# A change to a kernel

A Trainium2 kernel in Tile. Each change is traced through the code before it is run; then its result is given, and at the end why.

## The inputs

From the reference program:

~~~python
D_MODEL = 1024
BATCH = 1
SEQ = 1024
DEPTH = 1
GRID_W = 64
CTX_LEN = 256
GLA_HEADS = 4
GLA_DK = 64
GLA_DV = 128
GLA_WIDTH = GLA_HEADS * GLA_DV
GATE_RANK = 16
GATE_NORMALIZER = 16.0
CHUNK = 64
POOL_WINDOWS = (2, 4, 8, 16)
POOL_GROUP = 128
POOL_WIDTH = POOL_GROUP * len(POOL_WINDOWS)
MIX_WIDTH = GLA_WIDTH + POOL_WIDTH
Q_COLS = GLA_HEADS * GLA_DK
K_COLS = GLA_HEADS * GLA_DK
V_COLS = GLA_WIDTH
G_COLS = GLA_WIDTH
A_COLS = 2 * GATE_RANK
P_COLS = POOL_WIDTH
OFF_K = Q_COLS
OFF_V = OFF_K + K_COLS
OFF_G = OFF_V + V_COLS
OFF_A = OFF_G + G_COLS
OFF_P = OFF_A + A_COLS
IN_COLS = OFF_P + P_COLS
N_GROUPS = 4
EXPERTS_PER_GROUP = 8
N_EXPERTS = N_GROUPS * EXPERTS_PER_GROUP
TOP_K_INNER = 2
D_EXPERT = 256
EPS = 1e-6
kernel_name = "hybrid_gla_pool_hmoe_prefix_dit"
_drawn_inputs = setup_inputs
def setup_inputs(seed: int = 0) -> dict:
    key = jax.random.key(seed)
    ks = jax.random.split(key, 24)
    f32 = jnp.float32
    def nrm(k, shape, s):
        return jax.random.normal(k, shape, f32) * s
    D = D_MODEL
    return {
        "x": nrm(ks[0], (BATCH, SEQ, D), 1.0),
        "c": nrm(ks[1], (BATCH, D), 1.0),
        "ctx": nrm(ks[2], (BATCH, CTX_LEN, D), 1.0),
        "c_ctx": nrm(ks[3], (D,), 1.0),
        "w_ada": nrm(ks[4], (DEPTH, D, 6 * D), D ** -0.5),
        "b_ada": nrm(ks[5], (DEPTH, 6 * D), 0.02),
        "norm1_g": 1.0 + nrm(ks[6], (DEPTH, D), 0.02),
        "w_in": nrm(ks[7], (DEPTH, D, IN_COLS), D ** -0.5),
        "w_decay": nrm(ks[8], (DEPTH, 2, GATE_RANK, GLA_HEADS * GLA_DK), GATE_RANK ** -0.5),
        "b_decay": nrm(ks[9], (DEPTH, 2, GLA_HEADS * GLA_DK), 0.1),
        "gla_norm_g": 1.0 + nrm(ks[10], (DEPTH, GLA_DV), 0.02),
        "w_pool": nrm(ks[11], (DEPTH, len(POOL_WINDOWS), POOL_GROUP, POOL_GROUP), POOL_GROUP ** -0.5),
        "pool_scale": 1.0 + nrm(ks[12], (DEPTH, POOL_WIDTH), 0.02),
        "w_out": nrm(ks[13], (DEPTH, MIX_WIDTH, D), MIX_WIDTH ** -0.5),
        "norm2_g": 1.0 + nrm(ks[14], (DEPTH, D), 0.02),
        "w_router_group": nrm(ks[15], (DEPTH, D, N_GROUPS), D ** -0.5),
        "w_router_expert": nrm(ks[16], (DEPTH, D, N_EXPERTS), D ** -0.5),
        "w_expert_in": nrm(ks[17], (DEPTH, N_EXPERTS, D, 2 * D_EXPERT), D ** -0.5),
        "w_expert_out": nrm(ks[18], (DEPTH, N_EXPERTS, D_EXPERT, D), D_EXPERT ** -0.5),
        "final_norm_g": 1.0 + nrm(ks[19], (D,), 0.02),
    }
def setup_inputs(seed=0):
    import zlib
    import numpy as np
    out = dict(_drawn_inputs(seed))
    spreads = {}
    factors = {}
    for name, (base, spread) in spreads.items():
        noise = np.random.default_rng([zlib.crc32(name.encode()), seed]).standard_normal(out[name].shape)
        drawn = base * np.exp(spread * noise) if base else spread * noise
        out[name] = __import__('jax').numpy.asarray(drawn.astype(out[name].dtype))
    for name, factor in factors.items():
        out[name] = (out[name] * factor).astype(out[name].dtype)
    return out
~~~

## The kernel

This version passes the check below. Parts that the changes do not touch are left out, as marked.

~~~python
import itertools
from contextlib import ExitStack
import concourse.bass as bass
import concourse.tile as tile
from concourse import mybir
from concourse.bass import ds
from concourse._compat import with_exitstack
F32 = mybir.dt.float32
F32R = mybir.dt.float32r
BF = mybir.dt.bfloat16
I32 = mybir.dt.int32
U32 = mybir.dt.uint32
AF = mybir.ActivationFunctionType
OP = mybir.AluOpType
AX = mybir.AxisListType
PSUM = bass.MemoryType.PSUM
DRAM = bass.MemoryType.DRAM
P = 128
D = 1024
NT = 8
NCT = 2
H = 4
E = 32
EPS = 1e-6
NX = 28
NS = 6
ND = E - NS
NP = NS // 2
N3 = 2
NQ = N3 + 4
NU = NP + NQ + ND - 2 * NQ - N3
CAPS = [64] * NS + [32] * 5 + [48] * 3 + [64] * 6 + [80] * 2 + [96] * 3 + [128] * 5 + [256] * 2
NDB = 2
C_B, C_A, C_1 = NS + N3, NS + N3 + NQ, NS + N3 + 2 * NQ
PLACES = [*range(NS), *range(NS + 1, NS + 2 * N3, 2), *range(NS, NS + 2 * N3, 2), *range(NS + 2 * N3, C_A),
          *range(C_1 - 1, C_A - 1, -1), *range(C_1, E)]
ORDER = [*range(NP), 9, 3, 10, 11, 5, 12, 6, 13, 14, 4, 15, 16, 7, 19, 17, 20, 18, 8]
N_W1 = 7
NXB = 2
BIG = 1.0e6
O_ID, O_MF, O_MB, O_CF, O_CB, O_DM, O_LE = (128 * j for j in range(7))
O_IND = 896
O_S2 = 898
O_TRI = 900
O_IO = 1028
O_I8 = 1156
O_TOK = 1164
O_RK = 1165
O_CP = O_RK + E
O_X = O_CP + E
N_CST = O_X + NX
def constants():
    import numpy as np
    s = np.arange(P)[:, None]
    t = np.arange(P)[None, :]
    c = np.zeros((P, N_CST), np.float32)
    half = P // 2
    c[:, O_ID:O_ID + P] = s == t
    c[:, O_MF:O_MF + P] = ((s <= t).astype(np.float32) - (s < half)) / 16.0
    c[:, O_MB:O_MB + P] = ((s >= t).astype(np.float32) - (s >= half)) / 16.0
    c[:, O_CF:O_CF + P] = (s > t) / 16.0
    c[:, O_CB:O_CB + P] = (s < t) / 16.0
    c[:, O_DM:O_DM + P] = 1.0 + (s == t)
    c[:, O_LE:O_LE + P] = s <= t
    c[:, O_IO:O_IO + P] = t
    c[:, O_TRI:O_TRI + P] = s < t
    c[:half, O_IND] = 1.0 / 16.0
    c[half:, O_IND + 1] = 1.0 / 16.0
    for j in range(4):
        c[32 * j, O_S2] = 1.0
        c[32 * j + 1, O_S2 + 1] = 1.0
    c[:, O_I8:O_I8 + 8] = np.arange(8)[None, :] - 1000.0
    c[:, O_TOK] = np.arange(P) + 1.0
    c[:, O_RK:O_RK + E] = PLACES
    c[:, O_CP:O_CP + E] = [CAPS[r] for r in PLACES]
    c[:, O_X:O_X + NX] = np.arange(NX)[None, :]
    inv = np.zeros((4, 16, 64), np.float32)
    for g, w in enumerate((2, 4, 8, 16)):
        lo = w // 2
        hi = w - 1 - lo
        cnt = []
        for n in (16, 64):
            i = np.arange(n)
            cnt.append(np.clip(i + hi + 1, 0, n) - np.clip(i - lo, 0, n))
        inv[g] = 1.0 / (cnt[0][:, None] * cnt[1][None, :]).astype(np.float32)
    return c, inv.reshape(4, 1024)
def row_bcast(ap_row, n, parts=P):
    return bass.AP(tensor=ap_row.tensor, offset=ap_row.offset, ap=[[0, parts], [1, n]])
@with_exitstack
def hybrid_layer(ctx, tc, x, c, ctx_in, c_ctx, w_ada, b_ada, norm1_g, w_in, w_decay, b_decay, gla_norm_g,
                 w_pool, pool_scale, w_out, norm2_g, w_rg, w_re, w_e_in, w_e_out, final_g, cst_d, inv_d, out):
    nc = tc.nc
    ve, sc, gp, te, sy = nc.vector, nc.scalar, nc.gpsimd, nc.tensor, nc.sync
    x = x[0]
    ctx_in = ctx_in[0]
    w_ada = w_ada[0]
    b_ada = b_ada[0]
    w_in = w_in[0]
    w_out = w_out[0]
    w_e_in = w_e_in[0]
    w_e_out = w_e_out[0]
    out = out[0]
    const = ctx.enter_context(tc.tile_pool(name="const", bufs=1))
    dram = ctx.enter_context(tc.tile_pool(name="scratch", bufs=1, space=DRAM))
    kvb_d = [dram.tile([P, 1280], F32, name=f"kvb_d{i}") for i in range(NT)]
    g_d = [dram.tile([P, 512], F32, name=f"g_d{i}") for i in range(NT)]
    mod_d = dram.tile([4096], F32, name="mod_d")
    h2_d = dram.tile([D, D], F32, name="h2_d")
    x2_d = dram.tile([D, D], F32, name="x2_d")
    tab_d = dram.tile([P, NX, 4], I32, name="tab_d")
    ident = const.tile([P, P], F32, name="ident")
    mhalf = const.tile([P, 8], F32, name="mhalf")
    phe = ExitStack()
    early = phe.enter_context(tc.tile_pool(name="early", bufs=1, side="right"))
    cse = early.tile([P, O_TRI - O_MF], F32, name="cse")
    mask_f, mask_b, ctx_f, ctx_b, dmask, mle = (cse[:, o - O_MF:o - O_MF + P] for o in
                                                (O_MF, O_MB, O_CF, O_CB, O_DM, O_LE))
    mle = mle.bitcast(I32)
    ind = cse[:, O_IND - O_MF:O_IND - O_MF + 2]
    phx = ExitStack()
    phr = ExitStack()
    rowp = phr.enter_context(tc.tile_pool(name="rowp", bufs=1, side="right"))
    xp = phx.enter_context(tc.tile_pool(name="xp", bufs=4, side="right"))
    cc = xp.tile([16, P], F32, name="cc", bufs=1)
    vec = xp.tile([28, P], F32, name="vec", bufs=1)
    cT = early.tile([P, 8, 32], F32, name="cT")
    Acol = early.tile([P, 2, 8], F32, name="Acol")
    Scol = early.tile([P, 2, 8], F32, name="Scol")
    vcol = early.tile([P, 28], F32, name="vcol")
    n1col, pscol, shcol, sccol = vcol[:, 0:8], vcol[:, 8:12], vcol[:, 12:20], vcol[:, 20:28]
    sel2 = early.tile([P, 2], F32, name="sel2")
    gnb = early.tile([P, P], F32, name="gnb")
# ... lines 133 to 139 left out
    def rms_rstd(dst, ss, n, width):
        ve.tensor_scalar(dst, ss, 1.0 / width, EPS, op0=OP.mult, op1=OP.add)
        gp.tensor_tensor(dst, dst, mhalf[:, :n], OP.pow)
    def split(hi, lo, src, en=ve):
        sc.activation(hi, src, AF.Copy)
        en.tensor_tensor(lo, src, hi.bitcast(F32), OP.subtract)
    ps = ctx.enter_context(tc.tile_pool(name="ps", bufs=1, space=PSUM))
    turn = {}
    def bank(*banks):
        turn[banks] = (turn.get(banks, -1) + 1) % len(banks)
        b = banks[turn[banks]]
        return ps.tile([P, 512], F32, name=f"bank{b}", tag=f"bank{b}")
    mixp = ExitStack()
    mp = mixp.enter_context(tc.tile_pool(name="mixp", bufs=1))
    mix = mp.tile([P, NT, 8, P], F32, name="mix")
    flat = mix.rearrange("p i k n -> p (i k n)")
    pcol = [flat[:, (4 + g) * D:(5 + g) * D] for g in range(4)]
    ph1 = ExitStack()
    main = ph1.enter_context(tc.tile_pool(name="main", bufs=1))
    wst = main
    hall = main.tile([P, 8, 1280], F32, name="hall")
    def load_split(pool, cols, tag, kper=2, w=w_in, bufs=4):
        n = sum(b - a for a, b in cols)
        his, los = [], []
        def step(kk):
            raw = wst.tile([P, 1024], F32, name="wraw", tag="wraw", bufs=2)[:, 0:kper * n]
# ... lines 166 to 171 left out
            hi = pool.tile([P, kper, n], F32R, name=tag + "h", tag=tag + "h", bufs=bufs)
            lo = pool.tile([P, kper, n], F32R, name=tag + "l", tag=tag + "l", bufs=bufs)
# ... lines 174 to 178 left out
    def tile_split(i, en=ve):
        hh = wst.tile([P, 8, P], F32R, name="hh", bufs=2)
        hl = wst.tile([P, 8, P], F32R, name="hl", bufs=2)
        split(hh, hl, hall[:, :, i * P:(i + 1) * P], en)
        return hh, hl
    def tokproj(dst, hs, w, ks=range(8)):
        (ah, al), (bh, bl) = hs, w
        for k in ks:
            te.matmul(dst, lhsT=ah[:, k], rhs=bh[k], start=(k == 0), stop=False)
            te.matmul(dst, lhsT=ah[:, k], rhs=bl[k], start=False, stop=False)
            te.matmul(dst, lhsT=al[:, k], rhs=bh[k], start=False, stop=(k == 7))
    arow = [None]
    def ada_row(b, g, k):
        if k == 0:
            bg = rowp.tile([P, 256], F32, name="bg", bufs=1)
# ... lines 194 to 197 left out
        wt = rowp.tile([P, D], F32, name="wat", bufs=3)
# ... lines 199 to 205 left out
    with tc.tile_pool(name="pp", bufs=2) as pp, \
# ... lines 207 to 209 left out
        def x_load(i):
            xs = xts[i] = xp.tile([P, D], F32, name="xs")
            sy.dma_start(xs, x[i * P:(i + 1) * P] if i < NT else ctx_in[(i - NT) * P:(i - NT + 1) * P])
        rs = {}
        def x_sq(i):
            junk = xp.tile([P, D], BF, name="junk", bufs=1)
            ss = xp.tile([P, 1], F32, name="ss")
            sc.activation(junk, xts[i], AF.Square, accum_out=ss)
            rs[i] = xp.tile([P, 1], F32, name="rstd")
            rms_rstd(rs[i], ss, 1, float(D))
        def x_scale(i):
            ve.tensor_scalar(xts[i], xts[i], rs[i], None, op0=OP.mult)
# ... lines 222 to 234 left out
        def ada_load(kp):
            raw = wraw[kp] = wst.tile([P, 2, 512], F32, name="wraw", tag="wraw", bufs=2)
            sy.dma_start(raw, w_in[kp * 256:(kp + 1) * 256, 1568:2080].rearrange("(k p) n -> p k n", p=P))
            wa[kp] = []
            for kk in range(2):
                for s in range(2):
                    n = 4 * kp + 2 * kk + s
                    t = (rowp.tile([P, D], F32, name="wat", bufs=3) if n % 7 < 3 else
                         xp.tile([P, D], F32, name="wa", bufs=4)).rearrange("p (k n) -> p k n", n=256)
                    sy.dma_start(t, w_ada[kk * 512:(kk + 1) * 512, s * D + kp * 256:s * D + (kp + 1) * 256]
                                 .rearrange("(k p) n -> p k n", p=P))
                    wa[kp].append(t)
        ada = {}
        def ada_cols(kp):
            acc = bank(6)
            for kk in range(2):
                for s in range(2):
                    for j in range(4):
                        te.matmul(acc[32 * j:32 * j + 32, 256 * s:256 * s + 256], lhsT=cT[:, 4 * kk + j, :],
                                  rhs=wa[kp][2 * kk + s][:, j], start=(kk + s == 0), stop=(kk + s == 2))
            r = ada[kp] = xp.tile([P, 512], F32, name="adar", bufs=2)
            ve.tensor_copy(r, acc)
        def ada_T(kp):
            r = ada[kp]
            m = bank(7)
            for s in range(4):
                te.matmul(m[:, 2 * s:2 * s + 2], lhsT=r[:, s * P:(s + 1) * P], rhs=sel2, start=True, stop=True)
            for u in range(2):
                k = 2 * kp + u
                ve.tensor_scalar(Scol[:, :, k], m[:, 2 * u:2 * u + 2], shcol[:, k:k + 1], None, op0=OP.add)
                ve.tensor_scalar(Acol[:, :, k], m[:, 4 + 2 * u:6 + 2 * u], sccol[:, k:k + 1], n1col[:, k:k + 1],
                                 op0=OP.add, op1=OP.mult)
        def wp_split(kp):
            hi = pp.tile([P, 2, 512], F32R, name="wph", bufs=4)
            lo = pp.tile([P, 2, 512], F32R, name="wpl", bufs=4)
            split(hi, lo, wraw[kp])
            for j in range(2):
                wph[2 * kp + j] = hi[:, j]
                wpl[2 * kp + j] = lo[:, j]
        def affine(en, k, lo, hi, t):
            en.tensor_scalar(hall[:, k, lo:hi], hall[:, k, lo:hi], Acol[:, t, k:k + 1], Scol[:, t, k:k + 1],
                             op0=OP.mult, op1=OP.add)
        ph_ = {}
        def prep(half, k, first=True):
            if first:
                affine(ve, k, half * 512, half * 512 + 512, 0)
            hh = pp.tile([P, 512], F32R, name="phh", bufs=3)
            hl = pp.tile([P, 512], F32R, name="phl", bufs=3)
            split(hh, hl, hall[:, k, half * 512:(half + 1) * 512])
            ph_[half, k] = hh, hl
        def pool_mm(acc, half, k, gs):
            hh, hl = ph_[half, k]
            for g in gs:
                cs = slice(g * P, (g + 1) * P)
                te.matmul(acc[g], lhsT=wph[k][:, cs], rhs=hh, start=(k == 0), stop=False)
                te.matmul(acc[g], lhsT=wpl[k][:, cs], rhs=hh, start=False, stop=False)
            for g in gs:
                cs = slice(g * P, (g + 1) * P)
                te.matmul(acc[g], lhsT=wph[k][:, cs], rhs=hl, start=False, stop=(k == 7))
        def pool_out(acc, half, gs):
            for g in gs:
                dst = pcol[g][:, half * 512:(half + 1) * 512]
                if g % 2:
                    ve.tensor_copy(dst, acc[g])
                else:
                    sc.activation(dst, acc[g], AF.Copy)
# ... lines 301 to 318 left out
        ve.tensor_scalar(sccol, sccol, 1.0, None, op0=OP.add)
# ... lines 320 to 356 left out
        def row_step():
            n = next(rows_)
            ada_row(6 + n // 8, 2 + n // 8, n % 8)
        prep(1, 0)
# ... lines 361 to 404 left out
        gpool = phg.enter_context(tc.tile_pool(name="gp", bufs=2, side="right"))
# ... lines 406 to 418 left out
    def pool_group(g):
# ... lines 420 to 423 left out
        inv = kvw.tile([P, D], F32, name="inv")
# ... lines 425 to 430 left out
        bufs = [b, a]
# ... lines 432 to 460 left out
    kvw = phw.enter_context(tc.tile_pool(name="kvw", bufs=1))
    for g in range(4):
        pool_group(g)
    wdec = kvw.tile([33, H, 2, 64], F32, name="wdec")
# ... lines 465 to 468 left out
    aexts = [kvw.tile([P, 33], F32, name=f"aext{j}") for j in range(2)]
# ... lines 470 to 473 left out
    for i in range(NT):
# ... lines 475 to 477 left out
        gs = gpool.tile([P, 512], F32, name="gs")
# ... lines 479 to 488 left out
    smain = phs.enter_context(tc.tile_pool(name="smain", bufs=1, side="right"))
    St = smain.tile([P, 2, H, P], F32, name="St")
    wpg = smain.tile([P, 4, P], F32, name="wpg")
    rows = smain.tile([24, P], F32, name="rows")
    sy.dma_start(wpg, w_pool[0].rearrange("g c d -> c g d"))
    sy.dma_start(rows[0:8], mod_d[D:2 * D].rearrange("(k p) -> k p", p=P))
    sy.dma_start(rows[8:16], mod_d[2 * D:3 * D].rearrange("(k p) -> k p", p=P))
    sy.dma_start(rows[16:24], norm2_g.rearrange("b (k p) -> (b k) p", p=P))
    X = smain.tile([P, NT + NCT, 3, H], F32, name="X")
    dS = smain.tile([P, NT + NCT, H, P], F32, name="dS")
    def hview(ap):
        return ap.rearrange("p (h r d) -> p h r d", h=H, r=2)
    def dir_bcast(ap):
        return ap.rearrange("p (h d) -> p h d", h=H)[:, :, None, :].to_broadcast([P, H, 2, 64])
    def state_step(lo, n, i, prev, last):
        q = slice(lo, lo + 64)
        nxt = St[q, n % 2]
        if not last:
            for h in range(H):
                ve.scalar_tensor_tensor(nxt[:, h], prev[:, h], X[q, i, 2, h:h + 1], dS[q, i, h],
                                        op0=OP.mult, op1=OP.add)
        if i < NT:
            ve.tensor_tensor(dS[q, i], prev, X[q, i, 0, :][:, :, None].to_broadcast([64, H, P]), OP.mult)
        return nxt
    with tc.tile_pool(name="kv", bufs=2) as kv:
# ... lines 514 to 516 left out
        def k_proj(n, ks):
            if ks[0] == 0:
                st[n] = dict(hs=tile_split(order[n]), pk=bank(2, 3))
            tokproj(st[n]["pk"][:, 0:288], st[n]["hs"], wka, ks)
        def v_proj(n, ks):
            if ks[0] == 0:
                st[n]["pv"] = bank(6, 4)
            tokproj(st[n]["pv"], st[n]["hs"], wv, ks)
        def decay_in(n):
            s = st[n]
            kvb = s["kvb"] = kv.tile([P, 1280], F32, name="kvb")
            aext = aexts[n % 2]
            ve.tensor_copy(aext[:, 0:32], s["pk"][:, 256:288])
            sc.activation(kvb[:, 512:768], s["pk"][:, 0:256], AF.Copy)
            pa = bank(5)
            te.transpose(pa[0:33, 0:P], aext, ident)
            aT = s["aT"] = kv.tile([33, P], F32, name="aT")
            ve.tensor_copy(aT, pa[0:33, 0:P])
        def decay(n):
            s = st[n]
            pz = bank(0)
            te.matmul(pz, lhsT=s["aT"], rhs=wdec.rearrange("r h d k -> r (h d k)"), start=True, stop=True)
            t1 = s["t1"] = kv.tile([P, 512], F32, name="t1")
            la = s["la"] = kv.tile([P, 512], F32, name="la")
            sc.activation(t1, pz, AF.Abs)
            sc.activation(t1, t1, AF.Exp, scale=-1.0)
            sc.activation(t1, t1, AF.Ln, bias=1.0)
            ve.scalar_tensor_tensor(la, pz, 0.0, t1, op0=OP.min, op1=OP.subtract)
# ... lines 545 to 580 left out
        def q_proj(i):
            hs = tile_split(i)
            pq = bank(2, 3)
            tokproj(pq[:, 0:256], hs, wq)
            sc.activation(hall[:, i, D:], pq[:, 0:256], AF.Copy, scale=0.125)
        def v_out(n):
            s = st[n]
            sc.activation(s["kvb"][:, 768:1280], s["pv"], AF.Copy)
            if order[n] < NT:
                sy.dma_start(kvb_d[order[n]], s["kvb"])
# ... lines 591 to 623 left out
    wop = ph1.enter_context(tc.tile_pool(name="wop", bufs=1))
    wo, wo_steps = load_split(wop, [(0, 512)], "wo", w=w_out)
    hflat = hall.rearrange("p i n -> p (i n)")
    hslab = [hflat[:, j * D:(j + 1) * D] for j in range(10)]
    gta, shm, scm = hslab[0:3]
    rp = ExitStack()
    rc = rp.enter_context(tc.tile_pool(name="rc", bufs=1))
    wr = rc.tile([P, 8, 36], F32, name="wr")
    sy.dma_start(wr[:, :, 0:4], w_rg[0].rearrange("(k p) n -> p k n", p=P))
    sy.dma_start(wr[:, :, 4:36], w_re[0].rearrange("(k p) n -> p k n", p=P))
    tri = rc.tile([P, P], BF, name="tri")
    ones = rc.tile([P, P], BF, name="ones")
    gp.dma_start(tri, cst_d[:, O_TRI:O_TRI + P])
    gp.memset(ones, 1.0)
    csl = rc.tile([P, N_CST - O_IO], F32, name="csl")
# ... lines 639 to 641 left out
    bias = rc.tile([P, 36], F32, name="bias")
    lga = rc.tile([P, NT, 36], F32, name="lga")
    ss0 = rc.tile([P, NT], F32, name="ss0")
    def logit_part(src):
        pt = bank(6, 4, 5)
        for j in range(4):
            te.transpose(pt[:, j * P:(j + 1) * P], src[:, j * P:(j + 1) * P], ident)
        return pt
    def logit_mm(b, xT):
        pl = bank(3)[:, 0:36]
        for j in range(4):
            te.matmul(pl, lhsT=xT[:, j], rhs=wr[:, 4 * b + j], start=(j == 0), stop=(j == 3))
        return pl
    def out_proj(i, w):
        hh = wst.tile([P, 8, P], F32R, name="hh", bufs=2)
        hl = wst.tile([P, 8, P], F32R, name="hl", bufs=2)
        src = mix[:, i]
        sc.activation(hh, src, AF.Copy)
        (gp if i and w is not wo else ve).tensor_tensor(hl, src, hh.bitcast(F32), OP.subtract)
        return bank(2) if w is wo else bank(0, 2), (hh, hl)
    with tc.tile_pool(name="qp", bufs=2) as qp:
        wbs = qp.tile([P, 36], F32, name="wbs", bufs=1)
        onef = qp.tile([P, P], F32, name="onef", bufs=1)
        gp.memset(onef, 1.0)
        def pool_mix(half):
            po = [bank(0, 1, 7, 6) for g in range(4)]
            for g in range(4):
                te.matmul(po[g], lhsT=wpg[:, g], rhs=pcol[g][:, half * 512:(half + 1) * 512], start=True, stop=True)
            for g in range(4):
                sc.activation(mix[:, 4 * half:4 * half + 4, 4 + g], po[g].rearrange("p (i n) -> p i n", i=4), AF.Copy,
                              scale=pscol[:, g:g + 1])
        def router_cols():
            pt = bank(6, 4, 5)
            te.transpose(pt[:, 0:24], rows, ident[:24, :24])
            col = qp.tile([P, 24], F32, name="col", bufs=1)
            ve.tensor_copy(col, pt[:, 0:24])
            ve.scalar_tensor_tensor(col[:, 8:16], col[:, 8:16], 1.0, col[:, 16:24], op0=OP.add, op1=OP.mult)
            wb = qp.tile([P, 8, 36], F32, name="wb", bufs=1)
            ve.tensor_tensor(wb, wr, col[:, 0:8][:, :, None].to_broadcast([P, 8, 36]), OP.mult)
            ve.tensor_tensor(wr, wr, col[:, 8:16][:, :, None].to_broadcast([P, 8, 36]), OP.mult)
            ve.tensor_reduce(wbs, wb.rearrange("p k n -> p n k"), AX.X, OP.add)
        def router_bias():
            pb = bank(6, 4, 5)
            te.matmul(pb[:, 0:36], lhsT=onef, rhs=wbs, start=True, stop=True)
            ve.tensor_copy(bias, pb[:, 0:36])
        at = {}
        def qk_rows(i):
# ... lines 689 to 691 left out
            vb = qp.tile([P, 256], F32, name="vb", bufs=3)
            sy.dma_start(vb, kvb_d[i][:, D:])
            s["v"] = [kvb[:, 768:896], kvb[:, 896:1024], vb[:, 0:P], vb[:, P:]]
            s["g"] = qp.tile([P, 512], F32, name="gs2")
            sy.dma_start(s["g"], g_d[i])
            kb = s["kb"] = qp.tile([P, 512], F32, name="kb")
# ... lines 698 to 702 left out
        def qk_T(i):
            s = at[i]
            s["q"] = qp.tile([P, 512], F32, name="qbT", bufs=3)
            s["k"] = qp.tile([P, 512], F32, name="kbT")
            for dst, src in ((s["q"], s["qb"]), (s["k"], s["kb"])):
                pt = bank(6, 4, 5)
                for h in range(H):
                    te.transpose(pt[:, h * P:(h + 1) * P], src[:, h * P:(h + 1) * P], ident)
                if src is s["qb"]:
                    sc.activation(dst, pt, AF.Copy)
                else:
                    ve.tensor_copy(dst, pt)
        def scores(i):
            s = at[i]
            pf, pbk = bank(0), bank(1)
            for d, dst in ((1, pbk), (0, pf)):
                for h in range(H):
                    te.matmul(dst[:, h * P:(h + 1) * P], lhsT=s["k"][64 * d:64 * d + 64, h * P:(h + 1) * P],
                              rhs=s["q"][64 * d:64 * d + 64, h * P:(h + 1) * P], start=True, stop=True)
            am = s["a"] = qp.tile([P, H, P], F32, name="am", bufs=1)
            sc.activation(am.rearrange("p h t -> p (h t)"), pbk, AF.Copy)
            ve.copy_predicated(am, mle[:, None, :].to_broadcast([P, H, P]), pf.rearrange("p (h t) -> p h t", h=H))
            (ve if i < 2 else gp).tensor_tensor(am, am, dmask[:, None, :].to_broadcast([P, H, P]), OP.mult)
        def mix_heads(i):
# ... lines 727 to 732 left out
            og = s["o"] = qp.tile([P, H, P], F32, name="og", bufs=1)
            sc.activation(og.rearrange("p h t -> p (h t)"), po, AF.Square)
            ss = qp.tile([P, H], F32, name="oss")
# ... lines 736 to 739 left out
        def mix_out(i):
            pt = bank(6, 4, 5)
            for h in range(H):
                te.transpose(pt[:, h * P:(h + 1) * P], at[i]["o"][:, h], ident)
            sc.activation(mix[:, i, 0:4], pt.rearrange("p (h t) -> p h t", h=H), AF.Copy)
        def out0(i):
            ts_ = slice(i * P, (i + 1) * P)
            xr = qp.tile([P, 512], F32, name="xr")
            sy.dma_start(xr, x[ts_, 0:512])
            po, hs = out_proj(i, wo)
            tokproj(po, hs, wo)
            x2 = at[i]["x2"] = qp.tile([P, 512], F32, name="x2h")
            ve.tensor_tensor(x2, po, gta[:, 0:512], OP.mult)
            ve.tensor_tensor(x2, x2, xr, OP.add)
            sy.dma_start(x2_d[ts_, 0:512], x2)
            sc.activation(xr, x2, AF.Square, accum_out=ss0[:, i:i + 1])
        def logit0(i):
            pt = logit_part(at[i]["x2"])
            xT = qp.tile([P, 4, P], F32, name="xT")
            sc.activation(xT, pt.rearrange("p (j t) -> p j t", j=4), AF.Copy)
            at[i]["xT"] = xT
        def logit0_mm(i):
            sc.activation(lga[:, i], logit_mm(0, at[i]["xT"]), AF.Copy)
        with tc.manual_schedule(engines={mybir.EngineType.PE}):
# ... lines 764 to 769 left out
            for n in range(NT + 6):
# ... lines 771 to 776 left out
                if n == 6:
                    sc.dma_start(shm, row_bcast(mod_d[D:2 * D], D))
                    sc.dma_start(scm, row_bcast(mod_d[2 * D:3 * D], D))
                    for b in range(2):
                        ns = slice(b * 512, (b + 1) * 512)
                        n2b = qp.tile([P, 512], F32, name="xr")
# ... lines 783 to 789 left out
    late = ctx.enter_context(tc.tile_pool(name="late", bufs=1, side="right"))
    idx = late.tile([P, E], I32, name="idx")
    wtab = late.tile([P, NU], F32, name="wtab")
    idx_x = late.tile([P, NX], I32, name="idx_x")
    wtab_x = late.tile([P, NX], F32, name="wtab_x")
    eid_x = late.tile([P, NX], I32, name="eid_x")
    nxm = late.tile([P, 1], I32, name="nxm")
    one = late
    w1p = ctx.enter_context(tc.tile_pool(name="w1p", bufs=1, side="right"))
    rt = ctx.enter_context(tc.tile_pool(name="rt", bufs=1, side="right"))
    ohall = one.tile([P, NT, 2, E], F32, name="ohall")
    ohb = one.tile([P, NT, E], BF, name="ohb")
    wgt = one.tile([P, NT, 2], F32, name="wgt")
    posall = one.tile([P, NT, 2], F32, name="posall")
    tok = one.tile([P, NT], F32, name="tok")
    rst = one.tile([P, NT], F32, name="rst")
# ... lines 806 to 808 left out
    op = ph2.enter_context(tc.tile_pool(name="op", bufs=2))
    x2b = [op.tile([P, D], F32, name=f"x2b{j}", bufs=1) for j in range(3)]
    h2b = [op.tile([P, D], F32, name=f"h2b{j}", bufs=1) for j in range(2)]
    xTb = [op.tile([P, 4, P], F32, name=f"xTb{j}", bufs=1) for j in range(2)]
    tsum = bank(7)
    def onehot(dst, val, top, m, n):
        t = rt.tile([P, m, 8], F32, name="oh_t", tag="oh_t")[:, :, 0:n]
        for i in range(m):
            ve.scalar_tensor_tensor(t[:, i], val[:, i], top[:, i], i8[:, 0:n], op0=OP.is_ge, op1=OP.mult)
        mn = rt.tile([P, m, 1], F32, name="oh_m", tag="oh_m")
        ve.tensor_reduce(mn[:, :, 0], t, AX.X, OP.min)
        ve.tensor_tensor(dst, i8[:, None, 0:n].to_broadcast([P, m, n]), mn.to_broadcast([P, m, n]), OP.is_equal)
    def route(a, b):
        m = b - a
        rs = slice(a, b)
        def tl(name, *shape):
            return rt.tile([P, m, *shape], F32, name=name, tag=name)
        lg = lga[:, rs]
        gm = tl("gm", 1)
        ve.tensor_reduce(gm[:, :, 0], lg[:, :, 0:4], AX.X, OP.max)
        eg = tl("eg", 4)
        ve.tensor_tensor(eg, lg[:, :, 0:4], gm.to_broadcast([P, m, 4]), OP.subtract)
        sc.activation(eg, eg, AF.Exp)
        G = tl("G", 4)
        onehot(G, lg[:, :, 0:4], gm, m, 4)
        gsel = tl("gsel", 4, 8)
        ve.tensor_tensor(gsel, lg[:, :, 4:36].rearrange("p i (g e) -> p i g e", g=4),
                         G[:, :, :, None].to_broadcast([P, m, 4, 8]), OP.mult)
        s8 = tl("s8", 8)
        ve.tensor_reduce(s8, gsel.rearrange("p i g e -> p i e g"), AX.X, OP.add)
        top = tl("top", 8)
        for i in range(m):
            ve.max(top[:, i], s8[:, i])
        yield
        O = tl("O", 2, 8)
        e2 = tl("e2", 1)
        ve.tensor_tensor(e2, top[:, :, 1:2], top[:, :, 0:1], OP.subtract)
        sc.activation(e2, e2, AF.Exp)
        onehot(O[:, :, 0], s8, top[:, :, 0:1], m, 8)
        s8b = tl("s8b", 8)
        ve.scalar_tensor_tensor(s8b, O[:, :, 0], -3.0e38, s8, op0=OP.mult, op1=OP.add)
        onehot(O[:, :, 1], s8b, top[:, :, 1:2], m, 8)
        for ch in range(2):
            ve.tensor_tensor(ohall[:, rs, ch].rearrange("p i (g e) -> p i g e", g=4),
                             G[:, :, :, None].to_broadcast([P, m, 4, 8]),
                             O[:, :, ch][:, :, None, :].to_broadcast([P, m, 4, 8]), OP.mult)
        ve.tensor_tensor(ohb[:, rs], ohall[:, rs, 0], ohall[:, rs, 1], OP.add)
        den = tl("den", 1)
        ve.tensor_reduce(den[:, :, 0], eg, AX.X, OP.add)
        ve.scalar_tensor_tensor(den, e2, 1.0, den, op0=OP.add, op1=OP.mult)
        ve.reciprocal(wgt[:, rs, 0:1], den)
        ve.tensor_tensor(wgt[:, rs, 1:2], wgt[:, rs, 0:1], e2, OP.mult)
    def counts(a, b):
        pcum = bank(1)[:, 0:(b - a) * E].rearrange("p (i e) -> p i e", e=E)
        for i in range(a, b):
            for j in range(i):
                te.matmul(pcum[:, i - a], lhsT=ones, rhs=ohb[:, j], start=(j == 0), stop=False)
            te.matmul(pcum[:, i - a], lhsT=tri, rhs=ohb[:, i], start=(i == 0), stop=True)
        return pcum
    def place(a, b, pcum):
        m = b - a
        rs = slice(a, b)
        en = ve if b == NT else gp
        jk = rt.tile([P, m, 2, E], F32, name="jk", tag="jk")
        V = rt.tile([P, m, 2, 2, E], F32, name="V", tag="V")
        en.tensor_tensor(V[:, :, :, 0], ohall[:, rs],
                         tok[:, rs, None, None].to_broadcast([P, m, 2, E]), OP.mult)
        en.tensor_tensor(V[:, :, :, 1], ohall[:, rs], wgt[:, rs, :, None].to_broadcast([P, m, 2, E]), OP.mult)
        ve.tensor_tensor(jk, ohall[:, rs], pcum[:, :, None, :].to_broadcast([P, m, 2, E]), OP.mult)
        ve.tensor_reduce(posall[:, rs], jk, AX.X, OP.add)
        S = rt.tile([P, m, 2, P], F32, name="S", tag="S")
        for i in range(a, b):
            for ch in range(2):
                ve.tensor_scalar(S[:, i - a, ch], iota, posall[:, i, ch:ch + 1], None, op0=OP.is_equal)
        return V, S
    def tables(a, b, V, S):
        for i in range(a, b):
            for ch in range(2):
                te.matmul(tsum[:, 0:2 * E], lhsT=S[:, i - a, ch], rhs=V[:, i - a, ch].rearrange("p a e -> p (a e)"),
                          start=(i == 0 and ch == 0), stop=(i == NT - 1 and ch == 1))
    def finish_idx(ix, tokens):
        ve.tensor_scalar(ix, tokens, BIG, None, op0=OP.add)
    wo2, wo2_steps = load_split(wop, [(512, 1024)], "wo", w=w_out)
    def slab(pool, tag, bufs=1):
        return pool.tile([P, D], F32, name=tag, tag=tag, bufs=bufs)
    slabs = hslab[3:10] + [slab(w1p, f"wx{j}") for j in range(N_W1)] + [slab(wst, "wraw", 2) for j in range(2)]
    slabs += [mix[:, j].rearrange("p k n -> p (k n)") for j in range(NT)] + hslab[0:3]
    slabs += [slab(wst, "hl", 2) for j in range(2)]
    ring = [0]
    def wslab(src):
        t = slabs[ring[0] % len(slabs)]
        ring[0] += 1
        for h in range(2):
            half = src[h * P:(h + 1) * P] if src.shape[0] > P else src[:, h * 512:(h + 1) * 512]
            sy.dma_start(t[:, h * 512:(h + 1) * 512], half)
        return t
    def expert_slab(e, j):
        src = w_e_in if j < 4 else w_e_out
        src = src[e] if isinstance(e, int) else src[ds(e, 1), :, :].rearrange("a k n -> (a k) n")
        n = 256 if j < 4 else P
        return wslab(src[(j % 4) * n:(j % 4 + 1) * n])
    po1, x1, h1 = {}, {}, {}
    def out1_in(i):
        ts_ = slice(i * P, (i + 1) * P)
        xr = x1[i] = op.tile([P, 512], F32, name="xr")
        sy.dma_start(xr, x[ts_, 512:1024])
        sy.dma_start(x2b[i % 3][:, 0:512], x2_d[ts_, 0:512])
        po1[i], h1[i] = out_proj(i, wo2)
    def out1_x2(i):
        x2 = x2b[i % 3]
        ve.tensor_tensor(x2[:, 512:], po1[i], gta[:, 512:], OP.mult)
        ve.tensor_tensor(x2[:, 512:], x2[:, 512:], x1[i], OP.add)
        sy.dma_start(x2_d[i * P:(i + 1) * P, 512:], x2[:, 512:])
        sc.activation(h2b[i % 2][:, 512:], x2[:, 512:], AF.Square, accum_out=rst[:, i:i + 1])
    def out1_rstd(i):
        ss = rst[:, i:i + 1]
        ve.tensor_tensor(ss, ss, ss0[:, i:i + 1], OP.add)
        rms_rstd(ss, ss, 1, float(D))
    def out1_h2(i):
        h2 = h2b[i % 2]
        ve.scalar_tensor_tensor(lga[:, i], lga[:, i], rst[:, i:i + 1], bias, op0=OP.mult, op1=OP.add)
        if i == NT - 1:
            sc.activation(h2, x2b[i % 3], AF.Copy, scale=rst[:, i:i + 1])
            gp.tensor_tensor(h2, h2, scm, OP.mult)
        else:
            ve.scalar_tensor_tensor(h2, x2b[i % 3], rst[:, i:i + 1], scm, op0=OP.mult, op1=OP.mult)
        gp.tensor_tensor(h2, h2, shm, OP.add)
        sy.dma_start(h2_d[i * P:(i + 1) * P], h2)
    def logit1(i):
        pt = logit_part(x2b[i % 3][:, 512:])
        sc.activation(xTb[i % 2], pt.rearrange("p (j t) -> p j t", j=4), AF.Copy)
    def logit1_mm(i):
        pl = logit_mm(1, xTb[i % 2])
        ve.scalar_tensor_tensor(lga[:, i], pl, rst[:, i:i + 1], lga[:, i], op0=OP.mult, op1=OP.add)
    with tc.manual_schedule(engines={mybir.EngineType.PE, mybir.EngineType.DVE}):
        out1_in(0)
        for f in wo2_steps:
            f()
        rA, rB, rC = route(0, 3), route(3, 5), route(5, 8)
        group = None
        for n in range(NT):
            if n + 1 < NT:
                out1_in(n + 1)
            tokproj(po1[n], h1[n], wo2, range(3))
            if n:
                logit1(n - 1)
            tokproj(po1[n], h1[n], wo2, range(3, 8))
            if n:
                out1_h2(n - 1)
            if n in (4, 5):
                next(rA, None)
            if n == 6:
                next(rB, None)
            if group:
                tables(*group)
                group = None
            out1_x2(n)
            if n == 6:
                group = (0, 3) + place(0, 3, counts(0, 3))
            if n:
                logit1_mm(n - 1)
            out1_rstd(n)
        i = NT - 1
        next(rB, None)
        logit1(i)
        pcum = counts(3, 5)
        out1_h2(i)
        logit1_mm(i)
        group = (3, 5) + place(3, 5, pcum)
        next(rC)
        next(rC, None)
        tables(*group)
        tables(5, 8, *place(5, 8, counts(5, 8)))
        tfin = rt.tile([P, 2 * E], F32, name="tfin")
        ve.tensor_copy(tfin, tsum[:, 0:2 * E])
        finish_idx(idx[:, 0:NS], tsum[:, ND:E])
        tfin = rt.tile([P, 2 * E], F32, name="tfin")
        ve.tensor_copy(tfin, tsum[:, 0:2 * E])
    ph2.close()
    ph3 = ExitStack()
    mo = ph3.enter_context(tc.tile_pool(name="mo", bufs=2))
    slabs += [slab(wop, tag, 4) for tag in ("woh", "wol") for j in range(4)]
    xbufs = [mo.tile([P, D], F32, name="xg0", bufs=1)]
    gtm = mo.tile([P, D], F32, name="gtm", bufs=1)
    xbufs += [mo.tile([P, D], F32, name=f"xg{j}", bufs=1) for j in range(1, NXB)]
    for t in xbufs:
        ve.memset(t, 0.0)
    sc.dma_start(gtm, row_bcast(mod_d[3 * D:4 * D], D))
    ecol = iota[:, 0:E]
    cnt = one.tile([P, E], F32, name="cnt")
    rank = one.tile([E, 1], F32, name="rank")
    M = one.tile([E, E], F32, name="M")
    eid = one.tile([1, E], I32, name="eid")
    def expert_order():
        pt = bank(0, 2, 1)
        for j in range(NT):
            te.matmul(pt[:, 0:E], lhsT=ones, rhs=ohb[:, j], start=(j == 0), stop=(j == NT - 1))
        ve.tensor_copy(cnt, pt[:, 0:E])
        key = one.tile([E, E], F32, name="key")
        t = one.tile([E, E], F32, name="key_t")
        col = one.tile([E, 1], F32, name="key_c")
        ve.scalar_tensor_tensor(key, cnt[0:E], float(E), ecol[0:E], op0=OP.mult, op1=OP.add)
        ve.tensor_scalar(key[:, ND:], ecol[0:E, ND:], -float(E), None, op0=OP.add)
        ve.tensor_tensor(t, key, ident[0:E, 0:E], OP.mult)
        ve.tensor_reduce(col, t, AX.X, OP.add)
        ve.tensor_scalar(t, key, col, None, op0=OP.is_lt)
        ve.tensor_reduce(rank, t, AX.X, OP.add)
        ve.tensor_scalar(M, places[0:E], rank, None, op0=OP.is_equal)
    def order_tables():
        pe = bank(0, 2, 1)
        te.matmul(pe[0:1, 0:E], lhsT=tok0[0:E], rhs=M, start=True, stop=True)
        ve.tensor_scalar(eid, pe[0:1, 0:E], -1.0, None, op0=OP.add)
        pt = bank(7)
        for a in range(2):
            te.transpose(pt[0:E, a * P:(a + 1) * P], tfin[:, a * E:(a + 1) * E], ident)
        tT = rt.tile([E, 2, P], F32, name="tT")
        ve.tensor_copy(tT, pt[0:E, 0:2 * P].rearrange("p (a n) -> p a n", a=2))
        pt = bank(0, 2, 1)
        te.matmul(pt[:, 0:ND], lhsT=tT[:, 0], rhs=M[:, NS:], start=True, stop=True)
        w = pt[:, ND:ND + NU]
        te.matmul(w[0:64, 0:NP], lhsT=tT[:, 1, 0:64], rhs=M[:, 0:NP], start=True, stop=True)
        te.matmul(w[64:P, 0:NP], lhsT=tT[:, 1, 0:64], rhs=M[:, NP:NS], start=True, stop=True)
        te.matmul(w[0:64, NP:], lhsT=tT[:, 1, 0:64], rhs=M[:, C_A:], start=True, stop=True)
        te.matmul(w[64:P, NP:NP + NQ], lhsT=tT[:, 1, 0:64], rhs=M[:, C_B:C_A], start=True, stop=True)
        te.matmul(w[96:P, NP:NP + N3], lhsT=tT[:, 1, 0:32], rhs=M[:, NS:C_B], start=True, stop=True)
        te.matmul(w[64:P, NP + NQ:], lhsT=tT[:, 1, 64:P], rhs=M[:, C_1:], start=True, stop=True)
        finish_idx(idx[:, NS:], pt[:, 0:ND])
        ve.tensor_copy(wtab, w)
    def excess(dst, src):
        ve.tensor_scalar(dst, src, 0.0, None, op0=OP.is_gt)
        for j in range(1, 8):
            if j % 4 == 0:
                yield
            ve.scalar_tensor_tensor(dst, src, float(P * j), dst, op0=OP.is_gt, op1=OP.add)
    def extra_blocks():
        ones_e = one.tile([E, P], F32, name="ones_e")
        gp.memset(ones_e, 1.0)
        zer = one.tile([P, E], F32, name="zer")
        gp.memset(zer, 0.0)
        dg = one.tile([E, 3, E], F32, name="dg")
        cap = one.tile([E, 1], F32, name="cap")
        ve.tensor_tensor(dg[:, 0], M, caps[0:E], OP.mult)
        ve.tensor_reduce(cap, dg[:, 0], AX.X, OP.add)
        yield
        ve.tensor_scalar(dg[:, 0], ident[0:E, 0:E], cap, None, op0=OP.mult)
        ve.tensor_scalar(dg[:, 1], ident[0:E, 0:E], rank, None, op0=OP.mult)
        pt = bank(7)
        te.matmul(pt[:, 0:2 * E], lhsT=ones_e, rhs=dg[:, 0:2].rearrange("p a e -> p (a e)"), start=True, stop=True)
        yield
        er = one.tile([P, 3, E], F32, name="er")
        ve.tensor_copy(er[:, 0:2], pt[:, 0:2 * E].rearrange("p (a e) -> p a e", a=2))
        over = one.tile([P, E], F32, name="over")
        nx = one.tile([P, E], F32, name="nx")
        incl = over
        ve.tensor_tensor(over, cnt, er[:, 0], OP.subtract)
        yield from excess(nx, over)
        yield
        ve.tensor_tensor_scan(incl, nx, zer, 0.0, op0=OP.add, op1=OP.add)
        ve.tensor_tensor(er[:, 2], incl, nx, OP.subtract)
        ve.tensor_scalar(incl, incl, float(NDB), None, op0=OP.add)
        ve.tensor_copy(nxm, incl[:, E - 1:E])
        yield
        ve.tensor_tensor(dg[:, 0], incl[0:E], ident[0:E, 0:E], OP.mult)
        ve.tensor_reduce(cap, dg[:, 0], AX.X, OP.add)
        yield
        ve.tensor_scalar(dg[:, 0, 0:NX], xnum[0:E], cap, None, op0=OP.is_ge)
        pt = bank(7)
        te.matmul(pt[:, 0:NX], lhsT=ones_e, rhs=dg[:, 0, 0:NX], start=True, stop=True)
        obt = rt.tile([P, 3, 2, P], F32, name="S", tag="S").rearrange("p a b n -> p (a b n)")
        obt = obt[:, 0:NT * 2 * E].rearrange("p (n e) -> p n e", e=E)
        oh = ohall.rearrange("p i c e -> p (i c) e")
        pr = one.tile([P, 3, NT * 2], F32, name="pr")
# ... lines 1081 to 1088 left out
        q, tm, fl, slot, sec = (one.tile([P, NT * 2], F32, name=f"xq{j}") for j in range(5))
        xb = q
        ve.tensor_tensor(q, pf_, pcap, OP.subtract)
        ve.tensor_scalar(tm, q, 1.0, None, op0=OP.add)
        yield from excess(fl, tm)
        yield
        ve.tensor_scalar(tm, fl, 0.5, None, op0=OP.is_lt)
        ve.scalar_tensor_tensor(sec, pf_, P - 0.5, tm, op0=OP.is_gt, op1=OP.mult)
        ve.tensor_scalar(tm, fl, 0.5, None, op0=OP.is_gt)
# ... lines 1098 to 1110 left out
        for i in range(0, NT, 2):
            ox = rt.tile([P, 4, NX], F32, name="ox")
            ve.tensor_tensor(ox, xnum[:, None, :].to_broadcast([P, 4, NX]),
                             xb[:, 2 * i:2 * i + 4, None].to_broadcast([P, 4, NX]), OP.is_equal)
            V = rt.tile([P, 4, 2, NX], F32, name="Vx")
# ... lines 1116 to 1121 left out
            for j in range(4):
                n = 2 * i + j
                S = rt.tile([P, P], F32, name="Sx", bufs=2)
# ... lines 1125 to 1129 left out
        tfx = rt.tile([P, 2 * NX], F32, name="tfx")
# ... lines 1131 to 1133 left out
        tab = one.tile([P, NX, 4], I32, name="tab")
# ... lines 1135 to 1140 left out
    class Block:
        def __init__(self, parts, wt):
            self.parts = [(ev, pre, bass.IndirectOffsetOnAxis(ap=ix[0:hi - lo].bitcast(U32), axis=0), slice(lo, hi))
                          for ev, pre, ix, lo, hi in parts]
            self.m = m = parts[-1][4]
            self.wt = wt[0:m]
        def gather(self):
            self.xg = xbufs[nblk[0] % NXB][0:self.m]
            nblk[0] += 1
            for ev, pre, ix, q in self.parts:
                gp.indirect_dma_start(out=self.xg[q], out_offset=None, in_=h2_d, in_offset=ix, bounds_check=D - 1,
                                      oob_is_err=False)
        def weights(self, j):
            for ev, pre, ix, q in self.parts:
                if j not in pre:
                    if callable(ev):
                        if "e" not in pre:
                            pre["e"] = ev()
                        ev = pre["e"]
                    pre[j] = expert_slab(ev, j)
                yield pre[j], q
        def rows(self):
            m = self.m
            self.xT = wst.tile([P, 8, P], F32, name="hh", bufs=2)[:, :, 0:m]
            for b in range(2):
                pt = bank(6, 4)[:, 0:4 * m]
                for j in range(4):
                    k = 4 * b + j
                    te.transpose(pt[:, j * m:(j + 1) * m], self.xg[:, k * P:(k + 1) * P], ident[0:m, 0:m])
                pt = pt.rearrange("p (j t) -> p j t", j=4)
                if b:
                    ve.tensor_copy(self.xT[:, 4:8], pt)
                else:
                    sc.activation(self.xT[:, 0:4], pt, AF.Copy)
        def w1(self, kk):
            if kk == 0:
                self.ph = bank(5, 3)
            ws = list(self.weights(kk))
            for j in range(2):
                k = 2 * kk + j
                for w, q in ws:
                    te.matmul(self.ph[q], lhsT=self.xT[:, k, q], rhs=w[:, j * 512:(j + 1) * 512], start=(k == 0),
                              stop=(k == 7))
        def gate(self):
            m = self.m
            ga = self.ga = mo.tile([P, 256], F32, name="ga")[0:m]
            sc.activation(ga, self.ph[0:m, 0:256], AF.Silu)
            ve.tensor_tensor(ga, ga, self.ph[0:m, 256:512], OP.mult)
        def gate_T(self):
            m = self.m
            pt = bank(6, 4)[:, 0:2 * m]
            for j in range(2):
                te.transpose(pt[:, j * m:(j + 1) * m], self.ga[:, j * P:(j + 1) * P], ident[0:m, 0:m])
            self.gT = mo.tile([P, 2, P], F32, name="gT")[:, :, 0:m]
            sc.activation(self.gT, pt.rearrange("p (j t) -> p j t", j=2), AF.Copy)
        def w2(self):
            m = self.m
            py = [bank(0, 2, 1) for n in range(2)]
            for j in range(2):
                ws = list(self.weights(4 + j))
                for n in range(2):
                    for w, q in ws:
                        te.matmul(py[n][q], lhsT=self.gT[:, j, q], rhs=w[:, n * 512:(n + 1) * 512], start=(j == 0),
                                  stop=(j == 1))
            y = mo.tile([P, D], F32, name="y")[0:m]
            for n in range(2):
                ns = slice(n * 512, (n + 1) * 512)
                ve.scalar_tensor_tensor(y[:, ns], py[n][0:m], self.wt, gtm[0:m, ns], op0=OP.mult, op1=OP.mult)
            for ev, pre, ix, q in self.parts:
                gp.indirect_dma_start(out=x2_d, out_offset=ix, in_=y[q], in_offset=None, bounds_check=D - 1,
                                      oob_is_err=False, compute_op=OP.add)
    def part(c, lo):
        ev = ND + c if c < NS else lambda: sy.value_load(eid[0:1, c:c + 1], min_val=0, max_val=E - 1)
        return ev, {}, idx[:, c:c + 1], lo, lo + min(CAPS[PLACES[c]], P)
    extra = extra_blocks()
    units = []
    second = set()
    for u in ORDER:
        wt = wtab[:, u:u + 1]
        if u < NP + NQ:
            k = u - NP
            parts = [part(u, 0), part(u + NP, 64)] if k < 0 else [part(C_A + k, 0), part(C_B + k, 64)]
            if 0 <= k < N3:
                parts.append(part(NS + k, 96))
            units.append([Block(parts, wt)])
            continue
        c = C_1 + u - NP - NQ
        p = part(c, 0)
        units.append([Block([p], wt)])
        if CAPS[PLACES[c]] > P:
            s = PLACES[c] - (E - NDB)
            b = Block([(*p[0:2], idx_x[:, s:s + 1], 0, CAPS[PLACES[c]] - P)], wtab_x[:, s:s + 1])
            units[-1].append(b)
            second.add(b)
    blocks = [b for u in units for b in u]
    row_order, gather_order = iter(blocks), iter(blocks)
    def rows():
        next(row_order).rows()
        b = next(gather_order, None)
        if b:
            if b in second:
                for _ in extra:
                    pass
            b.gather()
    with tc.manual_schedule(engines={mybir.EngineType.PE}):
        for _ in range(NXB):
            next(gather_order).gather()
        expert_order()
        rows()
        for n in range(-1, len(units)):
            u, v, w = (units[n + k] if 0 <= n + k < len(units) else [] for k in range(3))
            for kk in range(2):
                for b in v:
                    b.w1(kk)
            for b in u:
                b.gate_T()
            if n < 0:
                order_tables()
            for b in v:
                b.w1(2)
            if n >= 1:
                next(extra, None)
            todo = len(w)
            if todo and len(v) == 1:
                rows()
                todo -= 1
            for b in v:
                b.w1(3)
                if todo:
                    rows()
                    todo -= 1
            for b in v:
                b.gate()
            if n >= 1:
                next(extra, None)
            for b in u:
                b.w2()
            if n >= 1:
                next(extra, None)
    nxv = nc.values_load(nxm[0:1, 0:1], min_val=NDB, max_val=NX)
    with tc.For_i(NDB, nxv) as n:
        row = mo.tile([P, 4], I32, name="row")
        sy.dma_start(row, tab_d[:, ds(n, 1), :].rearrange("p a f -> p (a f)"))
        ev = sy.value_load(row[0:1, 1:2], min_val=0, max_val=E - 1)
        b = Block([(ev, {}, row[:, 0:1], 0, P)], row[:, 2:3].bitcast(F32))
        b.gather()
        b.rows()
        for kk in range(4):
            b.w1(kk)
        b.gate()
        b.gate_T()
        b.w2()
    ph3.close()
    rp.close()
    ph1.close()
    mixp.close()
    with tc.tile_pool(name="tail", bufs=2) as tl:
        fgb = tl.tile([P, D], F32, name="fgb", bufs=1)
        y1 = [tl.tile([P, D], F32, name="y1", bufs=NT) for i in range(NT)]
        for i in range(NT):
            (sy if i % 2 else sc).dma_start(y1[i], x2_d[i * P:(i + 1) * P])
            if i == 1:
                sc.dma_start(fgb, row_bcast(final_g, D))
        for i in range(NT):
            jk = tl.tile([P, D], BF, name="jk3")
            ss = tl.tile([P, 1], F32, name="ss3")
            sc.activation(jk, y1[i], AF.Square, accum_out=ss)
            rms_rstd(ss, ss, 1, float(D))
            ve.scalar_tensor_tensor(y1[i], y1[i], ss, fgb, op0=OP.mult, op1=OP.mult)
            sy.dma_start(out[i * P:(i + 1) * P], y1[i])
_INS = ["x", "c", "ctx", "c_ctx", "w_ada", "b_ada", "norm1_g", "w_in", "w_decay", "b_decay", "gla_norm_g", "w_pool",
        "pool_scale", "w_out", "norm2_g", "w_router_group", "w_router_expert", "w_expert_in", "w_expert_out",
        "final_norm_g"]
_OUTS = [((1, 1024, 1024), "float32")]
def kernel(**inputs):
    import numpy as _np
    import concourse.bacc as _bacc
    import concourse.tile as _tile
    from concourse import mybir as _mybir
    from concourse.bass_utils import run_bass_kernel_spmd as _run
    nc = _bacc.Bacc("TRN2", target_bir_lowering=False, num_devices=1)
    arrays, args = {}, []
    named = [(name, _np.ascontiguousarray(inputs[name])) for name in _INS]
    named += list(zip(("const_a", "const_b"), constants()))
    for name, a in named:
        arrays[f"in_{name}_dram"] = a
        args.append(nc.dram_tensor(f"in_{name}_dram", a.shape, _mybir.dt.from_np(a.dtype), kind="ExternalInput").ap())
    for i, (shape, dtype) in enumerate(_OUTS):
        dt = _mybir.dt.from_np(_np.dtype(dtype))
        args.append(nc.dram_tensor(f"out_{i}_dram", shape, dt, kind="ExternalOutput").ap())
    with _tile.TileContext(nc) as tc:
        hybrid_layer(tc, *args)
    r = _run(nc, [arrays], core_ids=[0])
    return r.results[0]["out_0_dram"]
~~~

## The check

Each version is built for the chip and then run in the instruction-level simulator with its race detector on. The run must end, and the outputs must be finite and agree with the reference within bounds. A version can fail by a data race, a semaphore race, a deadlock, NaN or inf, wrong values, a read of memory that it has not written, or a refusal by the build. The simulator fills memory that was never written with NaN and refuses most reads of bytes that still belong to an earlier tile. Tile gives a tile its slot at its first write; tiles of one tag take their slots in the order in which the code first writes them, while other ready work may be reordered; a deadlock over slots is found when the kernel is built.

## Change 1, to the kernel above

~~~diff
--- before.py
+++ after.py
@@ -36,7 +36,8 @@
           *range(C_1 - 1, C_A - 1, -1), *range(C_1, E)]
 ORDER = [*range(NP), 9, 3, 10, 11, 5, 12, 6, 13, 14, 4, 15, 16, 7, 19, 17, 20, 18, 8]
 N_W1 = 7
-NXB = 2
+N_W2 = 2
+NXB = 3
 BIG = 1.0e6
 O_ID, O_MF, O_MB, O_CF, O_CB, O_DM, O_LE = (128 * j for j in range(7))
 O_IND = 896
@@ -892,7 +893,7 @@
     def slab(pool, tag, bufs=1):
         return pool.tile([P, D], F32, name=tag, tag=tag, bufs=bufs)
     slabs = hslab[3:10] + [slab(w1p, f"wx{j}") for j in range(N_W1)] + [slab(wst, "wraw", 2) for j in range(2)]
-    slabs += [mix[:, j].rearrange("p k n -> p (k n)") for j in range(NT)] + hslab[0:3]
+    slabs += [mix[:, j].rearrange("p k n -> p (k n)") for j in range(NT)]
     slabs += [slab(wst, "hl", 2) for j in range(2)]
     ring = [0]
     def wslab(src):
@@ -988,11 +989,9 @@
     ph3 = ExitStack()
     mo = ph3.enter_context(tc.tile_pool(name="mo", bufs=2))
     slabs += [slab(wop, tag, 4) for tag in ("woh", "wol") for j in range(4)]
-    xbufs = [mo.tile([P, D], F32, name="xg0", bufs=1)]
     gtm = mo.tile([P, D], F32, name="gtm", bufs=1)
-    xbufs += [mo.tile([P, D], F32, name=f"xg{j}", bufs=1) for j in range(1, NXB)]
-    for t in xbufs:
-        ve.memset(t, 0.0)
+    xbufs = hslab[0:NXB]
+    slabs += [slab(mo, f"wz{j}") for j in range(N_W2)]
     sc.dma_start(gtm, row_bcast(mod_d[3 * D:4 * D], D))
     ecol = iota[:, 0:E]
     cnt = one.tile([P, E], F32, name="cnt")
@@ -1234,19 +1233,21 @@
             second.add(b)
     blocks = [b for u in units for b in u]
     row_order, gather_order = iter(blocks), iter(blocks)
-    def rows():
-        next(row_order).rows()
+    def gather():
         b = next(gather_order, None)
         if b:
             if b in second:
                 for _ in extra:
                     pass
             b.gather()
+    def rows():
+        next(row_order).rows()
+        gather()
     with tc.manual_schedule(engines={mybir.EngineType.PE}):
         for _ in range(NXB):
-            next(gather_order).gather()
+            gather()
         expert_order()
-        rows()
+        next(row_order).rows()
         for n in range(-1, len(units)):
             u, v, w = (units[n + k] if 0 <= n + k < len(units) else [] for k in range(3))
             for kk in range(2):
@@ -1256,6 +1257,7 @@
                 b.gate_T()
             if n < 0:
                 order_tables()
+                gather()
             for b in v:
                 b.w1(2)
             if n >= 1:
~~~

### Trace

1. The hunks in order.
- Constants: adds `N_W2 = 2`; `NXB` goes from 2 to 3.
- `slabs`: `hslab[0:3]` leaves the weight ring.
- Pool `mo`: tiles `xg0`, `xg1` and their `ve.memset` go; `xbufs = hslab[0:NXB]` (views of `hall`); tiles `wz0`, `wz1` join the ring.
- `rows()` is split into `rows()` and `gather()`; the first `rows()` after `expert_order()` no longer gathers.
- That gather now follows `order_tables()` at `n < 0`.

2. Space and ring. `mo` loses two [128, 1024] fp32 tiles (2 × 4096 B a partition) and gains `wz0`, `wz1` with `bufs=1` (2 × 4096 B), so the total is unchanged. The ring had 7 + 7 + 2 + 8 + 3 + 2 + 8 = 37 slabs and now has 7 + 7 + 2 + 8 + 2 + 8 + 2 = 36. `wslab` is reached only through `expert_slab` from `Block.weights`, after the last `slabs +=`, so `len(slabs)` is 36 at every call. Each `wz` slab gets two DMAs, columns 0:512 and 512:1024, before a matmul reads it, so it is fully written.

3. Can a shorter ring overwrite a slab before its last traced read? Single blocks and multi-part blocks fetch in `weights(j)` and read in the same call, at most 3 slabs for `w1` and 3 per `j` for `w2`. The longer hold is a unit of two blocks sharing `pre`: `b1.w1(kk)` fetches and `b2.w1(kk)` reuses at once; `b1.w2()` fetches slabs 4 and 5, then `b2.w2()` reuses them. No more than a few fetches lie between, far below 36. The reuse of a slab is a write after reads on a tracked tile, which Tile orders.

4. What do the new `xbufs` hold? `gta, shm, scm = hslab[0:3]`, flat columns 0:3072 of `hall`. `shm` and `scm` are filled by `row_bcast` DMAs over all 128 partitions and 1024 columns. The fill of `gta` lies in lines left out; `out0` reads `gta[:, 0:512]` and `out1_x2` reads `gta[:, 512:]` on all partitions, so all of it is written and finite. The bytes belong to `hall` throughout, and `ph1.close()` comes after the dynamic loop, so no read falls on another tile's bytes.

5. The removed memset. `gather` uses `bounds_check=D - 1, oob_is_err=False`, and `finish_idx` adds `BIG`, so some rows may be skipped and keep earlier content. `rows()` transposes all `m` rows. Before, skipped rows held zeros or rows of `h2` from an earlier gather; now they hold `gta`, `shm`, `scm` or earlier rows. Could they give NaN or inf? `shm` is a shift row of order 1 and `scm` a scale row of order 1 to a few, the same size as `h2`. Tokens sit on the output partitions in `w1` (`lhsT=self.xT[:, k, q]`) and `w2`, so a stale row reaches only its own row of `y`, and the scatter uses the same `ix` with the same bounds check and drops it. The memsets carried only the wait that put zeros before the first gathers.

6. The last readers of the old contents: `out1_x2(7)` reads `gta` on VectorE; `out1_h2(7)` reads `scm` and `shm` on GpSimd. The gathers are traced later and write the same tile, so Tile adds write-after-read waits. The gather reads `h2_d`, stored after `gp.tensor_tensor(h2, h2, shm, OP.add)`, which also puts it behind those reads. `gtm`, used in `w2`, is a separate tile. The destination is SBUF, fp32, contiguous rows, with parts starting at 0, 64, 96 as before.

7. Is `idx` written before each gather? `finish_idx(idx[:, 0:NS], ...)` writes columns 0:6 early; `order_tables()` writes 6:32. `ORDER` begins 0, 1, 2, 9. With NP = 3, blocks 0, 1, 2 use columns (0, 3), (1, 4), (2, 5), all below 6, so the three opening gathers are covered. Block 3 is u = 9: NQ = 6, NP + NQ = 9, C_1 = 8 + 12 = 20, so c = 20, a late column. Under the old `rows()` this gather would have preceded `order_tables()`. The change places `gather()` directly after `order_tables()`, so column 20 is written first.

8. Buffer rotation, `xbufs[nblk % 3]`. Opening: g0→0, g1→1, g2→2; then r0 reads buffer 0. n = -1: `v` = unit 0, `order_tables()`, g3→0 after r0; `rows()` gives r1, then g4→1. n = 0: r2, then g5→2. In the middle r(k) is followed by g(k+3) into buffer k mod 3, the one just read. No buffer is refilled before its transposes are traced. The For_i body takes the next buffer, gathers, then reads.

9. Block count. `ORDER` has 21 units. PLACES indices 20..31 map to 20..31; CAPS has 256 at 30 and 31 (6+5+3+6+2+3+5 = 30). u = 19 gives c = 30, u = 20 gives c = 31. Positions in `ORDER`: 19 at unit 16, 17 at 17, 20 at 18, 18 at 19, 8 at 20. Blocks: 0..15, then 16, 17 (second), 18, 19, 20 (second), 21, 22: 23 blocks. Gathers: 3 + 1 + one per later `rows()`; g22 follows r19, and the remaining calls find `None`. The number of `rows` calls is unchanged.

10. When is `extra` drained at the latest? g17 follows r14, traced at n = 12 (`w` = unit 14); before, it followed r15 at n = 13. `extra` steps three times per n from n = 1, so 33 steps precede r14 plus one at n = 12. Any remainder is run by `for _ in extra` inside `gather()` before `b.gather()` reads `idx_x`. Its inputs `cnt`, `rank`, `M`, `posall` are long written. `bank(7)` after `order_tables()` is taken only by `extra_blocks`, so an earlier drain shifts no shared bank turn. Parts of `extra_blocks` are left out, including the write of `idx_x`; the drain line precedes the read whatever they contain.

11. Deadlock? PE follows trace order. g3 waits on r0 (PE, earlier) and on `finish_idx` (after `order_tables` matmuls, earlier); r3 comes at n = 1. Each gather waits on work traced before it, and each scatter on its own `w2`. `wz0`, `wz1` are single tiles with their own tags and wait for no release of a same-tag tile. Tags `wraw`, `hl`, `woh`, `wol` are first written in the same relative order. No cycle appears.

12. Race between weights and gathers? `hslab[3:10]` start at flat column 3072 and `xbufs` end there; with `hslab[0:3]` out of the ring no weight DMA lands in a gather buffer.

13. Weighing. No fault was found on the printed lines. The riskiest new access is g3 reading `idx[:, 20]`, closed by `gather()` following `order_tables()`; next is the transpose of skipped rows without the memset, closed by `gta, shm, scm = hslab[0:3]` being fully written with finite values. The residual risk is SBUF placement of `wz0`, `wz1`, equal in bytes to the removed tiles. The version is expected to pass.

Verdict before the run: it passes the check (chance of passing: 88 in 100).

### Result

The version passed the check.

## Why change 1 passed

A near version read memory that it had not written, or went out of bounds:

~~~text
RuntimeError: Attempt to read data for sbuf tensor idx_3735 (id: 464) accessed memory that's potentially conflicting with
  - dS_1484 (line 499, id: 246)
~~~

From that version to this one:

~~~diff
--- before.py
+++ after.py
@@ -1234,6 +1234,5 @@
     blocks = [b for u in units for b in u]
     row_order, gather_order = iter(blocks), iter(blocks)
-    def rows():
-        next(row_order).rows()
+    def gather():
         b = next(gather_order, None)
         if b:
@@ -1242,9 +1241,12 @@
                     pass
             b.gather()
+    def rows():
+        next(row_order).rows()
+        gather()
     with tc.manual_schedule(engines={mybir.EngineType.PE}):
         for _ in range(NXB):
-            next(gather_order).gather()
+            gather()
         expert_order()
-        rows()
+        next(row_order).rows()
         for n in range(-1, len(units)):
             u, v, w = (units[n + k] if 0 <= n + k < len(units) else [] for k in range(3))
@@ -1256,4 +1258,5 @@
             if n < 0:
                 order_tables()
+                gather()
             for b in v:
                 b.w1(2)
~~~

With `NXB = 3`, the opening loop gathers blocks 0 to 2. Their `idx` columns, 0 to 5, are written early by `finish_idx(idx[:, 0:NS], tsum[:, ND:E])`. The next block is `ORDER` entry 9, with `c = C_1 + u - NP - NQ` = 20 + 9 − 3 − 6 = 20. Only `finish_idx(idx[:, NS:], pt[:, 0:ND])` in `order_tables()` writes that column.

The rule comes from the code and the message: each gather must be traced after the write of the `idx` columns it reads, and the simulator refuses most reads of bytes still owned by an earlier tile.

The near version kept `rows()` after `expert_order()`, so block 3 was gathered before `order_tables()`. The message reports a read of `idx_3735` conflicting with `dS_1484`. It names no column; by the code, column 20 is the only unwritten `idx` column read before `order_tables()`, and `idx` and `dS` both lie in right-side pools. This version calls `next(row_order).rows()` there and moves `gather()` directly behind `order_tables()`.

With `NXB = 2` the same `rows()` line was safe: it gathered block 2 (columns 2 and 5), and block 3 came after `order_tables()`.

On a chip, the near version would likely use stale bytes as row indices (not run). The simulator pass settles nothing about the chip.

The trace in hindsight. Step 7 decided it: block 3 reads `idx` column 20, and `gather()` follows `order_tables()`; the near version's message bears this out. Step 4 rested on left-out lines for the fill of `gta`, step 5 for how `BIG` marks empty rows, and step 10 for the banks and the `idx_x` write in `extra_blocks`. The pass settles the placement of `wz0` and `wz1` and, in the simulator, the dropped memset.

To carry over. When a change deepens the prefetch of indirect gathers, list which block each early gather now reaches and which index columns it reads. Confirm that the code writing those columns is traced before that gather, above all where the index tile is filled in two stages.
